# A change to a kernel

A Trainium2 kernel in Tile. Each change is traced through the code before it is run; then its result is given, and at the end why.

## The inputs

From the reference program:

~~~python
D_MODEL = 1024
BATCH = 1
SEQ = 128
DEPTH = 1
DEC_BATCH = 1
DEC_SEQ = 1024
PAST_LEN = 128
GRID_W = 64
N_HEADS = 8
N_KV_HEADS = 2
HEAD_DIM = 128
GROUP = N_HEADS // N_KV_HEADS
ATTN_WIDTH = N_HEADS * HEAD_DIM
KV_WIDTH = N_KV_HEADS * HEAD_DIM
POOL_WINDOWS = (2, 4, 8, 16)
N_POOL_GROUPS = 4
POOL_GROUP_DIM = 128
POOL_WIDTH = N_POOL_GROUPS * POOL_GROUP_DIM
IN_WIDTH = ATTN_WIDTH + 2 * KV_WIDTH + POOL_WIDTH + 2 * D_MODEL
SPLITS = (ATTN_WIDTH, ATTN_WIDTH + KV_WIDTH, ATTN_WIDTH + 2 * KV_WIDTH,
          ATTN_WIDTH + 2 * KV_WIDTH + POOL_WIDTH, ATTN_WIDTH + 2 * KV_WIDTH + POOL_WIDTH + D_MODEL)
D_FF = 2816
N_MOD = 9
ROPE_THETA = 10000.0
Q_BLOCK = 128
LN_EPS = 1e-6
RMS_EPS = 1e-6
ALPHA = (2.0 * DEPTH) ** 0.25
BETA = (8.0 * DEPTH) ** -0.25
kernel_name = "hybrid_flow_prefix_gqa_pool_macaron"
_drawn_inputs = setup_inputs
def setup_inputs(seed: int = 0) -> dict:
    key = jax.random.key(seed)
    ks = jax.random.split(key, 24)
    f32 = jnp.float32
    def nrm(k, shape, scale):
        return jax.random.normal(k, shape, f32) * scale
    return {
        'x_prompt': nrm(ks[0], (BATCH, SEQ, D_MODEL), 1.0),
        'x_sample': nrm(ks[1], (DEC_BATCH, DEC_SEQ, D_MODEL), 1.0),
        'cache_k': nrm(ks[2], (DEC_BATCH, DEPTH, PAST_LEN, N_KV_HEADS, HEAD_DIM), 1.0),
        'cache_v': nrm(ks[3], (DEC_BATCH, DEPTH, PAST_LEN, N_KV_HEADS, HEAD_DIM), 1.0),
        'c': nrm(ks[4], (DEC_BATCH, D_MODEL), 1.0),
        'c_ctx': nrm(ks[5], (D_MODEL,), 1.0),
        'w_mod': nrm(ks[6], (DEPTH, D_MODEL, N_MOD * D_MODEL), 0.1 * D_MODEL ** -0.5),
        'b_mod': nrm(ks[7], (DEPTH, N_MOD * D_MODEL), 0.01),
        'ln_g': 1.0 + nrm(ks[8], (DEPTH, 3, D_MODEL), 0.02),
        'ln_b': nrm(ks[9], (DEPTH, 3, D_MODEL), 0.02),
        'ffn1_w1': nrm(ks[10], (DEPTH, D_MODEL, 2 * D_FF), D_MODEL ** -0.5),
        'ffn1_w2': nrm(ks[11], (DEPTH, D_FF, D_MODEL), BETA * D_FF ** -0.5),
        'w_in': nrm(ks[12], (DEPTH, D_MODEL, IN_WIDTH), D_MODEL ** -0.5),
        'q_norm_g': 1.0 + nrm(ks[13], (DEPTH, HEAD_DIM), 0.02),
        'k_norm_g': 1.0 + nrm(ks[14], (DEPTH, HEAD_DIM), 0.02),
        'pool_w': nrm(ks[15], (DEPTH, N_POOL_GROUPS, POOL_GROUP_DIM, POOL_GROUP_DIM), POOL_GROUP_DIM ** -0.5),
        'pool_scale': 1.0 + nrm(ks[16], (DEPTH, POOL_WIDTH), 0.1),
        'w_up_attn': nrm(ks[17], (DEPTH, ATTN_WIDTH, D_MODEL), ATTN_WIDTH ** -0.5),
        'w_up_pool': nrm(ks[18], (DEPTH, POOL_WIDTH, D_MODEL), POOL_WIDTH ** -0.5),
        'w_out': nrm(ks[19], (DEPTH, D_MODEL, D_MODEL), BETA * D_MODEL ** -0.5),
        'ffn2_w1': nrm(ks[20], (DEPTH, D_MODEL, 2 * D_FF), D_MODEL ** -0.5),
        'ffn2_w2': nrm(ks[21], (DEPTH, D_FF, D_MODEL), BETA * D_FF ** -0.5),
    }
def setup_inputs(seed=0):
    import zlib
    import numpy as np
    out = dict(_drawn_inputs(seed))
    spreads = {}
    factors = {'cache_k': 8.0,
     'cache_v': 8.0,
     'c': 3.271,
     'b_mod': 3.966,
     'ffn1_w1': 5.971,
     'ffn1_w2': 5.94,
     'q_norm_g': 8.0,
     'k_norm_g': 8.213,
     'pool_w': 3.765,
     'pool_scale': 8.0,
     'w_up_attn': 8.0,
     'w_up_pool': 3.737,
     'w_out': 3.679,
     'ffn2_w1': 5.874,
     'ffn2_w2': 5.878}
    for name, (base, spread) in spreads.items():
        noise = np.random.default_rng([zlib.crc32(name.encode()), seed]).standard_normal(out[name].shape)
        drawn = base * np.exp(spread * noise) if base else spread * noise
        out[name] = __import__('jax').numpy.asarray(drawn.astype(out[name].dtype))
    for name, factor in factors.items():
        out[name] = (out[name] * factor).astype(out[name].dtype)
    return out
~~~

## The kernel

This version passes the check below. Parts that the changes do not touch are left out, as marked.

~~~python
from collections import deque
from contextlib import ExitStack
from functools import partial
import concourse.bass as bass
import concourse.tile as tile
from concourse import mybir
from concourse._compat import with_exitstack
from concourse.masks import make_identity
F32 = mybir.dt.float32
F32R = mybir.dt.float32r
BF16 = mybir.dt.bfloat16
AF = mybir.ActivationFunctionType
ALU = mybir.AluOpType
AX = mybir.AxisListType
P = 128
D = 1024
KC = 8
NF = 22
G = 3
GT = 384
NT = 1152
HD = 128
ALPHA = 2.0 ** 0.25
EPS = 1e-6
SCALE = float(HD) ** -0.5
WINDOWS = (2, 4, 8, 16)
CTX0 = 8
LAT0 = 8 + 128 + 16
PW = LAT0 + 1024 + 8
LAT, CTX = 0, 1
LAG = 3
DVE_KC = (1, 4, 6)
LATE = 3
ORDER = "SSSTVTVTV"
class Layer:
    def __init__(self, tc, a, ctx):
        self.tc, self.nc, self.a = tc, tc.nc, a
        self.side = deque()
        self.n = self.n_op = 0
        ep = ctx.enter_context
        self.const = ep(tc.tile_pool(name="const", bufs=1))
        self.ph = self.xs = self.hs = None
        self.feed = ep(tc.tile_pool(name="feed", bufs=1))
        self.mods = iter(())
        self.ps = ep(tc.tile_pool(name="ps", bufs=8, space=bass.MemoryType.PSUM))
        self.dram = ep(tc.tile_pool(name="dram", bufs=1, space=bass.MemoryType.DRAM))
    def name(self, s):
        self.n += 1
        return f"{s}_{self.n}"
    def add_side(self, gen):
        self.side.append(gen)
    def tick(self, n=1):
        for _ in range(n):
            while self.side:
                try:
                    next(self.side[0])
                    break
                except StopIteration:
                    self.side.popleft()
    def flush(self):
        while self.side:
            self.tick()
    def bank(self):
        return self.ps.tile([P, 512], F32, tag="w", name=self.name("w"))
    def xslot(self, shape=(P, 2, GT)):
        return self.xs.tile(list(shape), F32R, tag="x", name=self.name("x"), bufs=12)
    def qslot(self):
        return self.hs.tile([P, 2, GT], F32, tag="q", name=self.name("q"), bufs=12)
    def kvslot(self, dt=F32R, shape=(P, 2, GT)):
        return self.hs.tile(list(shape), dt, tag="kv", name=self.name("kv"), bufs=12)
    def t(self, shape, tag, dt=F32, bufs=2, pool=None):
        return (pool or self.ph).tile(list(shape), dt, tag=tag, name=self.name(tag), bufs=bufs)
    def split(self, hi, lo, src):
        self.nc.scalar.activation(hi, src, AF.Copy)
        self.nc.vector.tensor_tensor(lo, src, hi.bitcast(F32), ALU.subtract)
    def load(self, out, src):
        self.last_load = self.nc.sync.dma_start(out, src).ins
    def raw_tile(self):
        return self.feed.tile([P, D], F32, tag="raw", name=self.name("raw"), bufs=5)
    def raw(self, src, n=D):
        r = self.raw_tile()[:, :n]
        self.load(r if len(src.shape) == 2 else r.rearrange("p (a b) -> p a b", a=src.shape[1]), src)
        return r
    def weight(self, src, n=D):
        r = self.raw(src, n)
        hi, lo = self.opnd()[:, :n], self.opnd()[:, :n]
        self.split(hi, lo, r)
        return hi, lo
    def mm3(self, out, lhs, rhs, start, stop):
        (lh, ll), (rh, rl) = lhs, rhs
        mm = partial(self.nc.tensor.matmul, skip_group_check=True)
        mm(out, lhsT=lh, rhs=rh, start=start, stop=False)
        mm(out, lhsT=lh, rhs=rl, start=False, stop=False)
        mm(out, lhsT=ll, rhs=rh, start=False, stop=stop)
    def transpose(self, out, src):
        self.nc.tensor.transpose(out, src, self.ident)
    def rows(self, t):
        return slice(t * P, (t + 1) * P)
    def setup(self):
        nc, a, c = self.nc, self.a, self.const
        self.sil_t = c.tile([P, 2, KC], F32, tag="silt", name="silt")
        nc.sync.dma_start(self.sil_t, a["c_t"])
        self.ones = c.tile([1, P], F32, tag="gr", name="ones", bufs=1)
        nc.vector.memset(self.ones, 1.0)
        self.sil = [c.tile([P, D], F32, tag=f"sil{cond}", name=f"sil{cond}") for cond in range(2)]
        nc.scalar.activation(self.sil_t, self.sil_t, AF.Silu)
        self.bmod = c.tile([P, 72], F32, tag="bmod", name="bmod")
        nc.gpsimd.dma_start(self.bmod, a["b_mod"])
        self.ident = c.tile([P, P], F32, tag="ident", name="ident")
        make_identity(nc, self.ident)
        self.mhalf = c.tile([P, 16], F32, tag="mhalf", name="mhalf")
        nc.gpsimd.memset(self.mhalf, -0.5)
        self.mod = c.tile([P, 2, 72], F32, tag="mod", name="mod")
        self.modulators = [c.tile([P, 2, 2, KC], F32, tag=f"md{i}", name=f"md{i}") for i in range(3)]
        dd = lambda s, n: self.dram.tile(list(s), F32, tag=n, name=n)
# ... lines 116 to 121 left out
    def spread(self, cond, rows):
        for h, row in enumerate(rows):
            b = self.bank()
            self.nc.tensor.matmul(b, lhsT=self.ones, rhs=row[:1], start=True, stop=True)
            self.nc.scalar.activation(self.sil[cond][:, h * 512 : (h + 1) * 512], b, AF.Silu)
    def head_chunk(self, src):
        tag = "b2" if self.chunks < 8 else "b1"
        self.chunks += 1
        w = self.pools[tag].tile([P, D], F32, tag=tag, name=self.name("wm"), bufs=12 if tag == "b2" else 8)
        self.load(w if len(src.shape) == 2 else w.rearrange("p (a b) -> p a b", a=src.shape[1]), src)
        return w
    def junk(self):
        if "tmp" in self.pools:
            return self.pools["tmp"].tile([P, D], BF16, tag="tmp", name=self.name("junk"), bufs=6)
        return self.t([P, D], "junk", dt=BF16, bufs=1)
    def mod_block(self, b, src):
        nc = self.nc
        w = self.raw(src)
        for cond in range(2):
            junk = self.junk()
            nc.vector.scalar_tensor_tensor(
                junk, w, 1.0, self.sil[cond], ALU.mult, ALU.mult,
                accum_out=self.mod[:, cond, b : b + 1],
            )
            yield
    def shift_scale(self, i, kind, cond, ks, m):
        b = self.bmod[:, (3 * i + kind) * KC + ks.start : (3 * i + kind) * KC + ks.stop]
        o = self.modulators[i][:, kind, cond, ks]
        if kind == 0:
            self.nc.vector.tensor_tensor(o, m, b, ALU.add)
        else:
            self.nc.vector.scalar_tensor_tensor(o, m, 1.0, b, ALU.add, ALU.add)
    def mod_head(self, kc):
        nc, a = self.nc, self.a
        if kc in DVE_KC:
# ... lines 157 to 167 left out
        acc = self.bank()
# ... lines 169 to 184 left out
    def mod_part(self, part):
# ... lines 186 to 190 left out
        for cond in range(2):
# ... lines 192 to 194 left out
            else:
                gt = c.tile([P, KC], F32, tag="gt", name=self.name("gt"), bufs=2)
# ... lines 197 to 201 left out
                gr = c.tile([KC, P], F32, tag="gr", name=self.name("gr"), bufs=1)
                nc.scalar.activation(gr, b[:KC, :P], AF.Copy)
                nc.gpsimd.dma_start(self.gate_d[i][cond], gr)
        yield
    def modulate(self, slot, src, i, kc, g, m=None):
        m = self.raw_tile()[:, :GT] if m is None else m
        if g == 0:
            self.modulated(m[:, :P], src[:, :P], i, CTX, kc)
            self.modulated(m[:, P:], src[:, P:], i, LAT, kc)
        else:
            self.modulated(m, src, i, LAT, kc)
        self.split(slot[:, 0, :], slot[:, 1, :], m)
    def x_early(self, src, i, out, wait):
        t = lambda tag, n: self.pools["xr"].tile([P, n], F32, tag=tag, name=self.name(tag), bufs=2)
        def load(q):
            r = t("xr", 768)
            self.nc.gpsimd.dma_start(r.rearrange("p (a b) -> p a b", a=3), src[0][:, :, q * 256 : (q + 1) * 256])
            return r
        r = [load(0), load(1)]
        for _ in range(wait):
# ... lines 222 to 233 left out
    def x_from_dram(self, src, i, g, out):
        for q in range(4):
            r = self.raw(src[g][:, :, q * 256 : (q + 1) * 256], 768)
            for k in range(2):
                b = self.bank()
                for t in range(3):
                    self.transpose(b[:, t * P : (t + 1) * P], r[:, t * 256 + k * P : t * 256 + (k + 1) * P])
                s = self.xslot()
                self.modulate(s, b[:, :GT], i, 2 * q + k, g)
                out.append(s)
                yield
    def norm_consts(self, i, pool):
        nc, a = self.nc, self.a
        lg = self.t([P, D], "lg", bufs=1, pool=pool)
        lb = self.t([P, D], "lb", bufs=1, pool=pool)
        with self.tc.issue_after(self.last_load):
            nc.sync.dma_start(lg, a["ln_g"][i].partition_broadcast(P))
            nc.sync.dma_start(lb, a["ln_b"][i].partition_broadcast(P))
        return lg, lb
    def norm_gates(self, i, pool):
        out = []
        for cond in range(2):
            t = self.t([P, D], f"gate{cond}", bufs=1, pool=pool)
            flat = self.gate_d[i][cond].rearrange("k p -> (k p)")
            self.nc.sync.dma_start(t, flat.partition_broadcast(P))
            out.append(t)
        return out
    def residual_norm(self, g, acc, *args):
        for j in range(3):
            yield from self.norm_tile(3 * g + j, (acc[0][j], acc[1][j]), *args)
    def norm_tile(self, t, acc, gates, aff, res_of, dst):
# ... lines 265 to 277 left out
        nc.vector.scalar_tensor_tensor(y, res, ALPHA, y, ALU.mult, ALU.add, accum_out=mu)
        nc.vector.tensor_scalar(mu, mu, -1.0 / D, None, ALU.mult)
        nc.scalar.activation(res, y, AF.Square, bias=mu, accum_out=rs)
        nc.gpsimd.tensor_scalar(rs, rs, 1.0 / D, EPS, ALU.mult, ALU.add)
# ... lines 282 to 288 left out
    def open_pools(self, stack, name, tags):
        tile_pool = lambda t: self.tc.tile_pool(name=f"{name}_{t}", bufs=1, reuse_waits="tile")
        self.pools = {t: stack.enter_context(tile_pool(t)) for t in tags}
        self.ph = None
    def opnd(self):
        self.n_op += 1
        if "op2" in self.pools and self.n_op % 4 == 0:
            return self.pools["op2"].tile([P, 1024], F32R, tag="op2", name=self.name("op"), bufs=2)
        return self.pools["op"].tile([P, 1024], F32R, tag="op", name=self.name("op"), bufs=self.op_bufs)
    def tsum(self):
        return self.pools["ts"].tile([P, 2, 512], F32, tag="ts", name=self.name("ts"), bufs=2)
    def tmp(self):
        return self.pools["tmp"].tile([P, 512], F32, tag="tmp", name=self.name("tmp"), bufs=6)
    def pc(self, dt=F32):
        bufs = 8 if "xm" in self.pools else 12
        return self.pools["pc"].tile([P, 512], dt, tag="pc", name=self.name("pc"), bufs=bufs)
    def xm(self, dt=F32):
        return self.pools["xm"].tile([P, 512], dt, tag="xm", name=self.name("xm"), bufs=4)
    def parted(self, src, tag, bufs):
        t = self.pools[tag].tile([P, 2, 512], F32R, tag=tag, name=self.name(tag), bufs=bufs)
        self.split(t[:, 0, :], t[:, 1, :], src)
        return t[:, 0, :], t[:, 1, :]
    def wide(self, src, n=1024):
        if n == 512:
            o = self.opnd()
            hi, lo = o[:, :512], o[:, 512:]
        else:
            hi, lo = self.opnd(), self.opnd()
        self.split(hi, lo, src)
        return hi, lo
    def flat(self, t):
        return t.rearrange("p a b -> p (a b)")
    def modulated(self, out, src, i, cond, kc):
        md = self.modulators[i]
        self.nc.scalar.activation(
            out, src, AF.Identity, bias=md[:, 0, cond, kc : kc + 1], scale=md[:, 1, cond, kc : kc + 1]
        )
    def piece_place(self, n, kc):
        if n == 0 and kc < 4 and "xm" in self.pools:
            return self.xm()
        if n == 0 and kc >= 4:
            if "b2" not in self.pools:
                return self.raw_tile()[:, :512]
            return self.pools["b2"].tile([P, 512], F32, tag="b2", name=self.name("xp"), bufs=12)
        return self.pc()
    def piece_input(self, n, kc):
        m = self.piece_place(n, kc)
        self.nc.sync.dma_start(m, self.a["x_l"][n, kc])
        self.modulated(m, m, 0, LAT, kc)
        return m
    def piece_dram(self, n, kc):
        r = self.raw(self.x2_d[1 + n][:, :, kc * P : (kc + 1) * P], 512)
        b = self.bank()
        for t in range(4):
            self.transpose(b[:, t * P : (t + 1) * P], r[:, t * P : (t + 1) * P])
        m = self.piece_place(n, kc)
        self.modulated(m, b, 2, LAT, kc)
        return m
    def first_operand(self, piece, kc):
        m = piece(0, kc)
        self.first.append(m)
        self.A["A11" if kc < 4 else "A12"].append(self.parted(m, "ax", 8))
    def open_early(self, right):
        right.close()
        tile_pool = lambda t: self.tc.tile_pool(name=f"up2_{t}", bufs=1, side="right", reuse_waits="tile")
        for t in ("ax", "xm"):
            self.pools[t] = right.enter_context(tile_pool(t))
        self.begin_operands()
        def gen():
            for kc in range(KC):
                self.first_operand(self.piece_dram, kc)
                yield
        self.add_side(gen())
    def begin_operands(self):
        self.first = []
        self.A = {n: [] for n in ("A11", "A12", "A22", "S1", "S2", "S3", "S4")}
    def sum_operands(self, piece, k):
        tt = self.nc.vector.tensor_tensor
        s, r = piece(1, k), piece(1, k + 4)
        tt(s, s, r, ALU.add)
        self.A["S1"].append(self.parted(s, "b1", 8))
        return s, r
    def next_operand(self, k, s, r):
        self.nc.vector.tensor_tensor(s, s, self.first[k], ALU.subtract)
        self.A["S2"].append(self.parted(s, "b1", 8))
    def last_operands(self, k, s, r):
        tt = self.nc.vector.tensor_tensor
        x = self.first[k + 4]
        tt(x, x, s, ALU.subtract)
        self.A["S4"].append(self.parted(x, "b2", 12))
        tt(s, r, s, ALU.subtract)
        self.A["S3"].append(self.parted(s, "b2", 12))
        self.A["A22"].append(self.parted(r, "b2", 12))
    def ctx_x(self, x, i, kcs):
        for kc in kcs:
            m = self.pc()[:, :P]
            self.modulated(m, x[kc], i, CTX, kc)
            ks = slice(kc % 4 * P, (kc % 4 + 1) * P)
            self.split(self.xc[kc // 4][0][:, ks], self.xc[kc // 4][1][:, ks], m)
    def ctx_up(self, b, w, kc, n):
        hi, lo = self.wide(self.raw(w, 2 * n), 2 * n)
        ks = slice(kc % 4 * P, (kc % 4 + 1) * P)
        xh, xl = self.xc[kc // 4]
        for s in range(2):
            ns = slice(s * n, (s + 1) * n)
            self.mm3(b[s][:, :n], (xh[:, ks], xl[:, ks]), (hi[:, ns], lo[:, ns]), kc == 0, kc == KC - 1)
            yield
    def ctx_ffn(self, i, x, w1c, w1t, w2):
        nc = self.nc
        place = self.xm if "xm" in self.pools else self.pc
        self.xc = [(place(F32R), place(F32R)) for _ in range(2)]
        x()
        yield
        acc = None
        for c in range(6):
            n = 256 if c == 5 else 512
            banks = [self.bank(), self.bank()]
            for kc in range(KC):
                yield from self.ctx_up(banks, w1t[kc] if c == 5 else w1c[c, kc], kc, n)
            h = self.pc()
            nc.scalar.activation(h[:, :n], banks[0][:, :n], AF.Silu)
            nc.vector.tensor_tensor(h[:, :n], h[:, :n], banks[1][:, :n], ALU.mult)
            yield
            if acc is None:
                acc = [self.bank(), self.bank()]
            b = self.bank()
            for j in range(n // P):
                self.transpose(b[:, j * P : (j + 1) * P], h[:, j * P : (j + 1) * P])
            hh, hl = self.pc(F32R), self.pc(F32R)
            self.split(hh[:, :n], hl[:, :n], b[:, :n])
            yield
            for j in range(n // P):
                f = 4 * c + j
                js = slice(j * P, (j + 1) * P)
                hi, lo = self.wide(self.raw(w2[f]))
                for d in range(2):
                    ds = slice(d * 512, (d + 1) * 512)
                    self.mm3(acc[d], (hh[:, js], hl[:, js]), (hi[:, ds], lo[:, ds]), f == 0, f == NF - 1)
                    yield
        for d in range(2):
            o = self.pc()
            nc.scalar.activation(o, acc[d], AF.Copy)
            nc.gpsimd.dma_start(self.fc_d[i][:, d * 512 : (d + 1) * 512], o)
            yield
    def up_unit(self, b, name, w, k, start, stop):
        ks = slice(k * P, (k + 1) * P)
        self.mm3(b, (w[0][:, ks], w[1][:, ks]), self.A[name][k], start, stop)
    def up_prod(self, b, name, w, start, ticks=1):
        for k in range(4):
            self.up_unit(b, name, w, k, start and k == 0, k == 3)
        self.tick(ticks)
        if name in ("A12", "S2", "A22"):
            next(self.mods, None)
    def keep_h(self, m, n, h, h_d):
        f, kh = m % 11, m // 11
        self.nc.gpsimd.dma_start(h_d[f // 2][:, 2 * kh + n, f % 2, :], h)
# ... lines 445 to 459 left out
    def up_pair(self, m, w1, h_d):
        nc = self.nc
        add, sub = (partial(nc.vector.tensor_tensor, op=o) for o in (ALU.add, ALU.subtract))
        halves = lambda t: (t[:, :512], t[:, 512:])
        ra, rb = self.raw(w1[2 * m]), self.raw(w1[2 * m + 1])
        (b11, b21), (b12, b22) = halves(ra), halves(rb)
        hi, lo = self.wide(ra)
        Y = self.bank()
        self.up_prod(Y, "A11", (hi[:, :512], lo[:, :512]), True)
        s1 = self.tmp()
        nc.scalar.activation(s1, Y, AF.Copy)
        yield
        t = self.tsum()
        sub(t[:, 0, :], b12, b11)
        sub(t[:, 1, :], b22, t[:, 0, :])
        t12 = self.wide(self.flat(t))
        Z = self.bank()
        self.up_prod(Z, "A12", (hi[:, 512:], lo[:, 512:]), True, 2 if m < 15 else 1)
        add(s1, Z, s1)
        nc.scalar.activation(s1, s1, AF.Silu)
        yield
        w22 = self.wide(b22, 512)
        X = self.bank()
        self.up_prod(X, "S1", [halves(w)[0] for w in t12], True)
        s5 = self.tmp()
        nc.scalar.activation(s5, X, AF.Copy)
        yield
        sub(b11, t[:, 1, :], b11)
        sub(b21, b21, t[:, 1, :])
        t34 = self.wide(ra)
        self.up_prod(Y, "S2", [halves(w)[1] for w in t12], False, 2)
        u2 = self.tmp()
        nc.scalar.activation(u2, Y, AF.Copy)
        yield
        self.up_prod(X, "S4", w22, False)
        add(u2, X, u2)
        nc.vector.tensor_tensor(u2, u2, s1, ALU.mult)
        self.keep_h(m, 0, u2, h_d)
        yield
        self.up_prod(Y, "S3", [halves(w)[0] for w in t34], False)
        add(s5, Y, s5)
        yield
        self.up_prod(Y, "A22", [halves(w)[1] for w in t34], False)
        sa = self.tmp()
        nc.scalar.activation(sa, Y, AF.Silu)
        nc.vector.tensor_tensor(s5, s5, sa, ALU.mult)
        self.keep_h(m, 1, s5, h_d)
        self.h_sums(m, u2, s5, h_d)
        yield
    def lead_half(self, w1, ab, p, row):
        return w1[2 * p + ab][:, row * 512 : (row + 1) * 512]
    def lead_prod(self, b, name, w, start):
        for k in range(4):
            self.up_unit(b, name, w, k, start and k == 0, k == 3)
    def lead_first(self, w1, norm):
        W = [self.wide(self.raw(self.lead_half(w1, 0, p, 0), 512), 512) for p in range(4)]
        Y = []
        for p in range(4):
            if p == 2:
                for _ in norm:
                    pass
            Y.append(self.bank())
            self.lead_prod(Y[p], "A11", W[p], True)
        return Y
    def lead(self, w1, h_d, piece, make, Y=None):
# ... lines 525 to 527 left out
        R = range(4)
        half = partial(self.lead_half, w1)
        part = lambda ab, p, row: self.raw(half(ab, p, row), 512)
        prod = self.lead_prod
        def ready(kc):
            make(kc)
            self.first_operand(piece, kc)
        def second(p, b, whole):
            if whole:
                prod(b, "A12", W2[p], True)
            add(s1[p], b, s1[p])
            nc.scalar.activation(s1[p], s1[p], AF.Silu)
        S = []
        if Y is None:
            ready(0)
            W = [self.wide(part(0, p, 0), 512) for p in R]
            Y = [self.bank() for p in R]
            for kc in range(4):
                ready(kc + 1)
                if kc == 2:
                    W2 = [self.wide(part(0, p, 1), 512) for p in R]
                for p in R:
                    self.up_unit(Y[p], "A11", W[p], kc, kc == 0, kc == 3)
            s1 = [self.tmp() for p in R]
            for p in R:
                copy(s1[p], Y[p])
            Z = [self.bank() for p in range(2)]
            for k in range(4):
                if k < 3:
                    ready(5 + k)
                if k >= 2:
                    S += [self.sum_operands(piece, j) for j in (2 * k - 4, 2 * k - 3)]
                for p in range(2):
                    self.up_unit(Z[p], "A12", W2[p], k, k == 0, k == 3)
            for p in R:
                second(p, Z[p] if p < 2 else self.bank(), p >= 2)
        else:
            W2 = [self.wide(part(0, p, 1), 512) for p in R]
            s1 = [self.tmp() for p in R]
            for p in R:
                copy(s1[p], Y[p])
            for p in R:
                second(p, self.bank(), True)
            self.first[4:] = [piece(0, 4 + k) for k in R]
            S = [self.sum_operands(piece, k) for k in R]
        ts = [self.tsum() for _ in range(2)]
        T = [ts[p // 2][:, p % 2, :] for p in R]
        X, s5 = [], []
        for p in R:
            r = self.raw_tile()
            for ab in range(2):
                self.load(r[:, ab * 512 : (ab + 1) * 512], half(ab, p, 0))
            sub(T[p], r[:, 512:], r[:, :512])
            X.append(self.bank())
            prod(X[p], "S1", self.wide(T[p], 512), True)
            self.next_operand(p, *S[p])
        for p in R:
            r = part(1, p, 1)
            sub(T[p], r, T[p])
            prod(Y[p], "S2", self.wide(T[p], 512), False)
            self.last_operands(p, *S[p])
        for p in R:
            s5.append(self.pc())
            copy(s5[p], X[p])
            u2 = self.tmp()
            copy(u2, Y[p])
            prod(X[p], "S4", self.wide(part(1, p, 1), 512), False)
            add(u2, X[p], u2)
            nc.vector.tensor_tensor(u2, u2, s1[p], ALU.mult)
            self.keep_h(p, 0, u2, h_d)
        for p in R:
            r = part(0, p, 0)
            sub(r, T[p], r)
            prod(Y[p], "S3", self.wide(r, 512), False)
            add(s5[p], Y[p], s5[p])
            r = part(0, p, 1)
            sub(r, r, T[p])
            prod(Y[p], "A22", self.wide(r, 512), False)
            sa = self.tmp()
            nc.scalar.activation(sa, Y[p], AF.Silu)
            nc.vector.tensor_tensor(s5[p], s5[p], sa, ALU.mult)
            self.keep_h(p, 1, s5[p], h_d)
    def up(self, w1, h_d):
        cur = self.up_pair(4, w1, h_d)
        next(cur), next(cur)
        for m in range(4, NF):
            nxt = self.up_pair(m + 1, w1, h_d) if m + 1 < NF else iter(())
            for _ in range(3):
                next(cur)
            next(nxt, None)
            next(cur)
            next(nxt, None)
            next(cur)
            cur = nxt
    def down(self, i, w2, h_d, norms, order, half, last):
# ... lines 623 to 625 left out
        ops = lambda: self.pools["so"].tile([P, 1024], F32R, tag="so", name=self.name("so"), bufs=12 if last else 6)
        where = {"M1": 0, "M2": 2, "M4": 3, "M6": 4, "M5": 5, "M3": 6, "M7": 7}
        chain = [None] * len(groups)
        def left(name, g):
            c = groups[g][1]
            r = self.pools["sr"].tile([P, 1024], F32, tag="sr", name=self.name("sr"), bufs=4 if last else 3)[:, : c * 512]
            self.load(r.rearrange("p (a b) -> p a b", a=c), h_d[g][:, where[name], :c, :])
            hi, lo = ops()[:, : c * 512], ops()[:, : c * 512]
            self.split(hi, lo, r)
            return hi, lo
        def weights(f, c, kh, cols):
            r = self.raw_tile()
            for j in range(c):
                self.load(r[:, j * 512 : (j + 1) * 512], w2[11 * kh + f + j][:, cols * 512 : (cols + 1) * 512])
            return r[:, : c * 512]
        def right(name, g):
# ... lines 642 to 644 left out
            if name == "M5":
                t = self.t([P, 1024], "tc", bufs=6, pool=self.pools["tc"])[:, :n]
                sub(t, weights(f, c, 0, 1), r)
                chain[g] = r = t
# ... lines 649 to 658 left out
            return hi, lo
        def unit(acc, S, T, c, j, first, end):
            js = lambda k: slice(k * 512 + j * P, k * 512 + (j + 1) * P)
            for k in range(c):
                ks = slice(k * 512, (k + 1) * 512)
                self.mm3(acc[j], (S[0][:, js(k)], S[1][:, js(k)]), (T[0][:, ks], T[1][:, ks]), first and k == 0, end and k == c - 1)
        def product(name, acc, start, done, tail=2, ticks=1):
            kept = []
            for g, (f, c) in enumerate(groups):
                S, T = left(name, g), right(name, g)
# ... lines 669 to 681 left out
        Y = [self.bank() for _ in range(4)]
        X = [self.bank() for _ in range(4)]
# ... lines 684 to 690 left out
        def done2(j):
            copy(y2[j][:, 0, :], Y[j])
            self.add_side(norm(half[1] + j, y2[j]))
        product("M4", Y, False, done2)
        product("M3", X, False, lambda j: add(y1[j][:, 1, :], X[j], y1[j][:, 1, :]), ticks=3)
        Z = [self.bank() for _ in range(4)]
        def done1(j):
            if last and j == 3:
                finish(Z[j])
                return
            add(y1[j][:, 0, :], Z[j], y1[j][:, 0, :])
            g = norm(half[0] + j, y1[j])
            if last:
                for _ in g:
                    pass
            else:
                self.add_side(g)
# ... lines 708 to 713 left out
    def ctx_sum(self, i):
        y = self.t([P, 2, 512], "yc", bufs=1, pool=self.pools["in"])
        with self.tc.issue_after(self.last_load):
            self.nc.sync.dma_start(self.flat(y), self.fc_d[i])
        return y
    def norms(self, i, res_of, dst):
# ... lines 720 to 726 left out
        def residual(t):
            if not last_stage(i):
                res = self.t([P, D], "res", bufs=2, pool=self.pools["in"])
                nc.gpsimd.dma_start(res, res_of(t))
                return res
            res = self.t([P, D], "tc", bufs=6, pool=self.pools["tc"])
            with self.tc.issue_after(self.last_load):
                nc.sync.dma_start(res, res_of(t))
            return res
        def small(n):
            return self.t([P, 1], n, pool=self.pools.get("sm"))
# ... lines 738 to 760 left out
        def norm(t, y):
# ... lines 762 to 768 left out
            nc.vector.scalar_tensor_tensor(y, res, ALPHA, y, ALU.mult, ALU.add, accum_out=mu)
            nc.vector.tensor_scalar(mu, mu, -1.0 / D, None, ALU.mult)
            nc.scalar.activation(res, y, AF.Square, bias=mu, accum_out=rs)
            nc.gpsimd.tensor_scalar(rs, rs, 1.0 / D, EPS, ALU.mult, ALU.add)
# ... lines 773 to 780 left out
    def ffn(self, i, head, res_of, dst, order, half, beside=None, begun=None):
# ... lines 782 to 784 left out
        with ExitStack() as st:
            if begun:
                keep, Y, below = begun
                st.callback(below)
                self.open_pools(st, "up" + s, ("op2", "ts", "b1", "tmp", "pc", "b2"))
                self.pools.update(keep)
            else:
                Y = None
                self.op_bufs = 8
                self.open_pools(st, "up" + s, ("tmp", "pc", "op", "ts", "b1", "ax", "b2"))
                self.begin_operands()
            piece, make, ctx_x, mods = head()
            self.lead(a["w1_" + s], h_d, piece, make, Y)
            self.mods = mods
            self.add_side(self.ctx_ffn(i // 2, ctx_x, a["w1c_" + s], a["w1t_" + s], a["w2_" + s]))
            self.up(a["w1_" + s], h_d)
            self.flush()
            for _ in self.mods:
                pass
        if beside:
            beside()
        with ExitStack() as st:
            self.open_pools(st, "down" + s, ("tc", "xr", "y", "in", "so", "op", "sr", "rest") if i == 0 else ("op", "sr", "tc", "rest", "in", "y", "so", "sm"))
            self.op_bufs = 6 if i == 0 else 12
            self.ph = self.pools["rest"]
            self.down(i // 2, a["w2_" + s], h_d, lambda: self.norms(i, res_of, dst), order, half, last_stage(i))
    def head_input(self):
        nc, a = self.nc, self.a
        def ctx_x():
            for q in range(4):
                x = self.pc()
                nc.sync.dma_start(x[:, :256], a["x_c"][q])
                self.ctx_x({q: x[:, :P], q + 4: x[:, P:256]}, 0, (q, q + 4))
        def mods():
            for part in range(2, 5):
                yield from self.mod_part(part)
        self.chunks = 0
        rows = [self.pc() for _ in range(4)]
        for h, row in enumerate(rows):
            nc.sync.dma_start(row[:1], a["c_rows"][h // 2][:, h % 2 * 512 : (h % 2 + 1) * 512])
        def make(kc):
            if kc == 0:
                self.spread(0, rows[:2])
            self.mod_head(kc)
            if kc == 0:
                self.spread(1, rows[2:])
        return self.piece_input, make, ctx_x, mods()
    def head_dram(self):
        def ctx_x():
            r = self.raw(self.x2_d[0])
            for k in range(0, KC, 4):
                b = self.bank()
                for j in range(4):
                    self.transpose(b[:, j * P : (j + 1) * P], r[:, (k + j) * P : (k + j + 1) * P])
                self.ctx_x({k + j: b[:, j * P : (j + 1) * P] for j in range(4)}, 2, range(k, k + 4))
        return self.piece_dram, lambda kc: None, ctx_x, self.mod_part(8)
    def x2_of(self, t):
        return self.x2_d[0] if t == 0 else self.x2_d[1 + (t - 1) // 4][:, (t - 1) % 4]
    def down_unit(self, acc, w, lhs, j, first, last):
        js = slice(j * P, (j + 1) * P)
        for part, wi, f, l in ((0, 0, first, False), (0, 1, False, False), (1, 0, False, last)):
            for h in range(2):
                self.nc.tensor.matmul(
                    acc[h][j], lhsT=lhs[:, part, js], rhs=w[wi][:, h * 512 : (h + 1) * 512], start=f, stop=l
                )
    def group_down(self, units, lhs):
        acc = [[self.bank() for _ in range(3)] for _ in range(2)]
        n = units.shape[0]
        for kc in range(n):
            w = self.weight(units[kc])
            self.tick()
            for j in range(3):
                self.down_unit(acc, w, lhs[kc], j, kc == 0, kc == n - 1)
        return acc
    def mixer_in(self, first, pool):
# ... lines 860 to 862 left out
        self.kc_T = pool.tile([P, 2, P], F32, tag="kcT", name="kcT")
        self.vc = [pool.tile([P, 256], F32R, tag=f"vc{i}", name=f"vc{i}") for i in range(2)]
        with tc.tile_pool(name="pq", bufs=2, reuse_waits="tile") as pq:
            self.ph = pq
            qg = pq.tile([P, 2, HD], F32, tag="qg", name="qg", bufs=1)
# ... lines 868 to 873 left out
            ck = pq.tile([P, 2, P], F32, tag="kvs", name="ck")
            nc.sync.dma_start(ck, a["cache_k"])
            self.split(self.kT[0][0][:, :, :P], self.kT[0][1][:, :, :P], ck)
            cv = pq.tile([P, 256], F32, tag="kvs", name="cv")
# ... lines 878 to 887 left out
    def rope_table(self, t, w, qg, pq):
        nc = self.nc
        cs = self.t([P, 2, 64], "cs", pool=pq)
        nc.scalar.dma_start(cs, self.a["rope"][:, t])
        tb = self.t([P, 4, 64], "tb", pool=pq)
        for k, (trig, half) in enumerate(((0, 0), (1, 1), (1, 0), (0, 1))):
            nc.gpsimd.tensor_tensor(tb[:, k, :], cs[:, trig, :], qg[:, w, half * 64 : half * 64 + 64], ALU.mult)
        return tb
    def rms_scale(self, ss, n, scale):
        nc = self.nc
        r = self.t([P, 8], "rr")
        nc.gpsimd.tensor_scalar(r[:, :n], ss, 1.0 / HD, EPS, ALU.mult, ALU.add)
        nc.gpsimd.tensor_tensor(r[:, :n], r[:, :n], self.mhalf[:, :n], ALU.pow)
        if scale != 1.0:
            nc.gpsimd.tensor_scalar(r[:, :n], r[:, :n], scale, None, ALU.mult)
        return r[:, :n]
    def rope(self, x, o, tb, nh, pq):
        nc = self.nc
        bc = lambda k: tb[:, k, :].unsqueeze(1).broadcast_to([P, nh, 64])
        x1, x2 = x[:, :, :64], x[:, :, 64:]
        for dst, y1, y2, k, op in ((o[:, :, :64], x1, x2, 0, ALU.subtract), (o[:, :, 64:], x1, x2, 2, ALU.add)):
            tt = self.t([P, 8, 64], "rt", pool=pq, bufs=1)[:, :nh, :]
            nc.vector.tensor_tensor(dst, y1, bc(k), ALU.mult)
            nc.vector.tensor_tensor(tt, y2, bc(k + 1), ALU.mult)
            nc.vector.tensor_tensor(dst, dst, tt, op)
    def staggered(self, chain, turn):
        out = [chain(0)]
        yield
        out.append(chain(1))
        yield
        yield from turn(0, out[0])
        out.append(chain(2))
        yield
        yield from turn(1, out[1])
        yield from turn(2, out[2])
# ... lines 923 to 943 left out
        def turn(j, kr):
            b = self.bank()
            for h in range(2):
                self.transpose(b[:, h * P : (h + 1) * P], kr[:, h, :])
            src = b[:, :256].rearrange("p (h t) -> p h t", h=2)
            if g == 0 and j == 0:
                nc.scalar.activation(self.kc_T, src, AF.Copy)
            else:
                js = slice(j * P, (j + 1) * P)
                self.split(self.kT[g][0][:, :, js], self.kT[g][1][:, :, js], src)
            yield
        yield from self.staggered(chain, turn)
    def queries(self, g, acc, qg, pq):
# ... lines 957 to 972 left out
        def turn(j, qr):
            for h in range(2):
                b = self.bank()
                for k in range(4):
                    self.transpose(b[:, k * P : (k + 1) * P], qr[:, 4 * h + k, :])
                for s in range(2):
                    nc.scalar.activation(
                        self.q[g][2 * h + s][:, :, j * P : (j + 1) * P],
                        b[:, 256 * s : 256 * s + 256].rearrange("p (h t) -> p h t", h=2), AF.Copy,
                    )
                yield
        yield from self.staggered(chain, turn)
    def feature_block(self, w, xT, paced=True):
        wh, wl = self.weight(w)
        acc = self.bank()
        for kc in range(KC):
            if kc == 2:
                self.tick()
            if kc == 5 and paced:
                next(self.mods, None)
            ks = slice(kc * P, (kc + 1) * P)
            x = xT[kc]
            self.mm3(acc[:, :GT], (wh[:, ks], wl[:, ks]), (x[:, 0, :], x[:, 1, :]), kc == 0, kc == KC - 1)
        return acc
    def project(self, g, xT, qg, pq, nxt):
        nc, a = self.nc, self.a
        def pin(i):
            acc = self.feature_block(a["w_pin"][i], xT, g > 0)
            dst = self.pin[i]
            if g == 0:
                nc.scalar.activation(dst[:, CTX0 : CTX0 + P], acc[:, :P], AF.Copy)
                nc.scalar.activation(dst[:, LAT0 : LAT0 + 256], acc[:, P:GT], AF.Copy)
            else:
                o = LAT0 + g * GT - P
                nc.scalar.activation(dst[:, o : o + GT], acc[:, :GT], AF.Copy)
        for i in range(4 if g + 1 < G else 4 - LATE):
            pin(i)
        def keyvals():
            kv = [self.bank() for _ in range(3)]
            for u in range(4):
                wh, wl = self.weight(a["w_kv"][u])
                self.tick()
                for k2 in range(2):
                    kc = 2 * u + k2
                    ws = slice(k2 * 512, (k2 + 1) * 512)
                    for j in range(3):
                        js = slice(j * P, (j + 1) * P)
                        self.mm3(kv[j], (xT[kc][:, 0, js], xT[kc][:, 1, js]), (wh[:, ws], wl[:, ws]), kc == 0, kc == KC - 1)
            self.add_side(self.keys(g, kv, qg, pq))
        def gate(d):
            sg = self.t([P, 2, GT], "sg")
            for s in range(2):
                acc = self.feature_block(a["w_gate"][2 * d + s], xT, g > 0 or d > 0)
                nc.scalar.activation(sg[:, s, :], acc[:, :GT], AF.Sigmoid)
            nc.gpsimd.dma_start(self.sg_d[g][d], sg.rearrange("p a b -> p (a b)"))
        if g + 1 < G:
            for d in range(KC):
                gate(d)
                if d == 3:
                    keyvals()
            self.side.appendleft(self.x_from_dram(self.x1_d, 1, g + 1, nxt))
            acc = self.group_down(a["w_q"], xT)
            while len(nxt) < KC:
                self.tick()
            self.add_side(self.queries(g, acc, qg, pq))
        else:
            gate(0)
            gate(1)
            keyvals()
            acc = self.group_down(a["w_q"], xT)
            self.add_side(self.queries(g, acc, qg, pq))
            for d in range(2, KC):
                gate(d)
            def late():
                for i in range(4 - LATE, 4):
                    pin(i)
                    yield
            self.late = late()
    def pooling(self, pool):
        nc, a = self.nc, self.a
        pwh, pwl = self.weight(a["pool_w"], 4 * P)
        psc = pool.tile([P, 4], F32, tag="psc", name="psc")
        nc.sync.dma_start(psc, a["pool_scale"])
        edge = pool.tile([P, 4, 16], F32, tag="edge", name="edge")
# ... lines 1057 to 1137 left out
    def scores(self, t, hp, s, qh, ql):
# ... lines 1139 to 1141 left out
        S = []
# ... lines 1143 to 1161 left out
    def probs(self, s, pr, pT):
        for c in range(G):
            b = self.bank()
            for j in range(3):
                self.transpose(b[:, j * P : (j + 1) * P], pr[:, c, j * P : (j + 1) * P])
            ph, pl = pT[c]
            self.split(ph[:, :, s, :], pl[:, :, s, :], b[:, :GT].rearrange("p (j t) -> p j t", j=3))
            yield
# ... lines 1170 to 1187 left out
    def attention(self, pool):
# ... lines 1189 to 1192 left out
        def start(k):
            if k >= len(pairs):
                return
            t, hp = pairs[k]
            g, j = divmod(t, 3)
            qh = self.t([P, 2, P], "qh", dt=F32R, pool=self.mix)
            ql = self.t([P, 2, P], "ql", dt=F32R, pool=self.mix)
            self.split(qh, ql, self.q[g][hp][:, :, j * P : (j + 1) * P])
            st[k] = [qh, ql, None]
# ... lines 1202 to 1205 left out
        V = nothing
        for n in range(n2 + LAG + 2):
# ... lines 1208 to 1210 left out
            S = T = nothing
            if n < n2:
                S = self.scores(*pairs[k], s, st[k][0], st[k][1])
            m = n - LAG
            if 0 <= m < n2:
# ... lines 1216 to 1218 left out
                T = self.probs(sm, pr.pop(m), st[km][2])
            m = n - LAG - 2
            if m >= 0 and m % 2 == 0:
                V = self.values(*pairs[m // 2], st.pop(m // 2)[2])
# ... lines 1223 to 1239 left out
        for kc in range(KC):
# ... lines 1241 to 1262 left out
    def run(self):
# ... lines 1264 to 1267 left out
        def beside():
            self.xs = right.enter_context(tc.tile_pool(name="xs", bufs=1, side="right", reuse_waits="tile"))
# ... lines 1270 to 1276 left out
        Y = self.mixer(x, right)
        def below(*_):
            right.close()
            mix.close()
        self.ffn(2, self.head_dram, self.x2_of, lambda t: a["y"][self.rows(t)], None, (1, 5), begun=(self.pools, Y, below))
    def mixer(self, x, right):
        tc, a = self.tc, self.a
        with tc.tile_pool(name="pin", bufs=1, reuse_waits="tile") as pool, tc.tile_pool(
            name="hs", bufs=1, reuse_waits="tile"
        ) as self.hs:
            self.pin = [pool.tile([P, PW], F32, tag=f"pin{i}", name=f"pin{i}") for i in range(4)]
            self.q = [[self.qslot() for _ in range(4)] for _ in range(G)]
            with tc.tile_pool(name="mix", bufs=1, reuse_waits="tile") as mix:
                self.mix = mix
                def mods():
                    for part in (5, 6):
                        yield from self.mod_part(part)
                self.mods = mods()
                self.mixer_in(x, mix)
                with tc.tile_pool(name="at", bufs=1, reuse_waits="tile") as ap:
                    self.ph = ap
                    self.attention(ap)
            with tc.tile_pool(name="uo", bufs=1, reuse_waits="tile") as ap:
# ... lines 1300 to 1315 left out
def last_stage(i):
    return i == 2
@with_exitstack
def layer_kernel(ctx: ExitStack, tc: tile.TileContext, a):
    Layer(tc, a, ctx).run()
_OUTS = {"y": (NT, D), "new_k": (P, 256), "new_v": (P, 256)}
# ... lines 1322 to 1325 left out
    def cols(w, nb):
        k = w.shape[0] // P
        return con(w.reshape(k, P, nb, P).transpose(2, 1, 0, 3)).reshape(nb, P, k * P)
    def paired(w):
        b = cols(w, w.shape[1] // P)
        n = b.shape[0] // 2
        return con(b.reshape(2, n, P, -1).transpose(1, 0, 2, 3)).reshape(2 * n, P, -1)
    def chunks(w, at, n, width):
        b = w.reshape(KC, P, 2, -1)[..., at : at + n * width].reshape(KC, P, 2, n, width)
        return con(b.transpose(3, 0, 1, 2, 4)).reshape(n, KC, P, 2 * width)
# ... lines 1336 to 1392 left out
def kernel(**inputs):
# ... lines 1394 to 1397 left out
    a = {k: nc.dram_tensor(k, v.shape, F32, kind="ExternalInput").ap() for k, v in arrays.items()}
    for k, shape in _OUTS.items():
        a[k] = nc.dram_tensor(k, shape, F32, kind="ExternalOutput").ap()
# ... lines 1401 to 1411 left out
~~~

## The check

Each version is built for the chip and then run in the instruction-level simulator with its race detector on. The run must end, and the outputs must be finite and agree with the reference within bounds. A version can fail by a data race, a semaphore race, a deadlock, NaN or inf, wrong values, a read of memory that it has not written, or a refusal by the build. The simulator fills memory that was never written with NaN and refuses most reads of bytes that still belong to an earlier tile. Tile gives a tile its slot at its first write; tiles of one tag take their slots in the order in which the code first writes them, while other ready work may be reordered; a deadlock over slots is found when the kernel is built.

## Change 1, to the kernel above

~~~diff
--- before.py
+++ after.py
@@ -304,8 +304,10 @@
         return self.pools["pc"].tile([P, 512], dt, tag="pc", name=self.name("pc"), bufs=bufs)
     def xm(self, dt=F32):
         return self.pools["xm"].tile([P, 512], dt, tag="xm", name=self.name("xm"), bufs=4)
-    def parted(self, src, tag, bufs):
-        t = self.pools[tag].tile([P, 2, 512], F32R, tag=tag, name=self.name(tag), bufs=bufs)
+    def part_place(self, tag, bufs):
+        return self.pools[tag].tile([P, 2, 512], F32R, tag=tag, name=self.name(tag), bufs=bufs)
+    def parted(self, src, tag, bufs, t=None):
+        t = self.part_place(tag, bufs) if t is None else t
         self.split(t[:, 0, :], t[:, 1, :], src)
         return t[:, 0, :], t[:, 1, :]
     def wide(self, src, n=1024):
@@ -324,11 +326,9 @@
             out, src, AF.Identity, bias=md[:, 0, cond, kc : kc + 1], scale=md[:, 1, cond, kc : kc + 1]
         )
     def piece_place(self, n, kc):
-        if n == 0 and kc < 4 and "xm" in self.pools:
-            return self.xm()
-        if n == 0 and kc >= 4:
-            if "b2" not in self.pools:
-                return self.raw_tile()[:, :512]
+        if n == 0 and "b2" not in self.pools:
+            return self.raw_tile()[:, :512]
+        if n == 0 and (kc >= 4 or "xm" in self.pools):
             return self.pools["b2"].tile([P, 512], F32, tag="b2", name=self.name("xp"), bufs=12)
         return self.pc()
     def piece_input(self, n, kc):
@@ -375,9 +375,10 @@
         tt = self.nc.vector.tensor_tensor
         x = self.first[k + 4]
         tt(x, x, s, ALU.subtract)
+        early = self.part_place("b2", 12) if "xm" in self.pools else None
         self.A["S4"].append(self.parted(x, "b2", 12))
         tt(s, r, s, ALU.subtract)
-        self.A["S3"].append(self.parted(s, "b2", 12))
+        self.A["S3"].append(self.parted(s, "b2", 12, early))
         self.A["A22"].append(self.parted(r, "b2", 12))
     def ctx_x(self, x, i, kcs):
         for kc in kcs:
@@ -405,7 +406,7 @@
             banks = [self.bank(), self.bank()]
             for kc in range(KC):
                 yield from self.ctx_up(banks, w1t[kc] if c == 5 else w1c[c, kc], kc, n)
-            h = self.pc()
+            h = self.tmp() if c == 0 and "xm" in self.pools else self.pc()
             nc.scalar.activation(h[:, :n], banks[0][:, :n], AF.Silu)
             nc.vector.tensor_tensor(h[:, :n], h[:, :n], banks[1][:, :n], ALU.mult)
             yield
@@ -538,7 +539,8 @@
             add(s1[p], b, s1[p])
             nc.scalar.activation(s1[p], s1[p], AF.Silu)
         S = []
-        if Y is None:
+        begun = Y is not None
+        if not begun:
             ready(0)
             W = [self.wide(part(0, p, 0), 512) for p in R]
             Y = [self.bank() for p in R]
@@ -568,19 +570,31 @@
                 copy(s1[p], Y[p])
             for p in R:
                 second(p, self.bank(), True)
-            self.first[4:] = [piece(0, 4 + k) for k in R]
-            S = [self.sum_operands(piece, k) for k in R]
+            self.tick(18)
         ts = [self.tsum() for _ in range(2)]
         T = [ts[p // 2][:, p % 2, :] for p in R]
         X, s5 = [], []
-        for p in R:
+        def first_sum(p):
             r = self.raw_tile()
             for ab in range(2):
                 self.load(r[:, ab * 512 : (ab + 1) * 512], half(ab, p, 0))
             sub(T[p], r[:, 512:], r[:, :512])
-            X.append(self.bank())
-            prod(X[p], "S1", self.wide(T[p], 512), True)
-            self.next_operand(p, *S[p])
+            return self.wide(T[p], 512)
+        if begun:
+            W = [first_sum(p) for p in R]
+            X = [self.bank() for p in R]
+            for k in R:
+                S.append(self.sum_operands(piece, k))
+                for p in R:
+                    self.up_unit(X[p], "S1", W[p], k, k == 0, k == 3)
+            self.first = [piece(0, k) for k in range(KC)]
+            for k in R:
+                self.next_operand(k, *S[k])
+        else:
+            for p in R:
+                X.append(self.bank())
+                prod(X[p], "S1", first_sum(p), True)
+                self.next_operand(p, *S[p])
         for p in R:
             r = part(1, p, 1)
             sub(T[p], r, T[p])
@@ -607,6 +621,8 @@
             nc.scalar.activation(sa, Y[p], AF.Silu)
             nc.vector.tensor_tensor(s5[p], s5[p], sa, ALU.mult)
             self.keep_h(p, 1, s5[p], h_d)
+            if begun:
+                self.tick(3)
     def up(self, w1, h_d):
         cur = self.up_pair(4, w1, h_d)
         next(cur), next(cur)
@@ -794,9 +810,13 @@
                 self.open_pools(st, "up" + s, ("tmp", "pc", "op", "ts", "b1", "ax", "b2"))
                 self.begin_operands()
             piece, make, ctx_x, mods = head()
+            context = self.ctx_ffn(i // 2, ctx_x, a["w1c_" + s], a["w1t_" + s], a["w2_" + s])
+            if begun:
+                self.add_side(context)
             self.lead(a["w1_" + s], h_d, piece, make, Y)
             self.mods = mods
-            self.add_side(self.ctx_ffn(i // 2, ctx_x, a["w1c_" + s], a["w1t_" + s], a["w2_" + s]))
+            if not begun:
+                self.add_side(context)
             self.up(a["w1_" + s], h_d)
             self.flush()
             for _ in self.mods:
@@ -997,7 +1017,7 @@
     def project(self, g, xT, qg, pq, nxt):
         nc, a = self.nc, self.a
         def pin(i):
-            acc = self.feature_block(a["w_pin"][i], xT, g > 0)
+            acc = self.feature_block(a["w_pin"][i], xT, False)
             dst = self.pin[i]
             if g == 0:
                 nc.scalar.activation(dst[:, CTX0 : CTX0 + P], acc[:, :P], AF.Copy)
~~~

### Trace

1. The diff, hunk by hunk.
- `part_place` is split out of `parted`, which gains an optional ready tile. The tags are ax, b1 and b2.
- `piece_place`: with n == 0 and no b2 pool, every kc now takes a raw tile (5 slots). With b2 open, kc >= 4, or any kc when xm exists, takes b2. xm is no longer used for pieces.
- `last_operands`: with xm open, the S3 tile object is created before S4's split.
- `ctx_ffn`: h of c == 0 goes to tmp (6 slots) when xm exists.
- `lead`: in the begun case, `self.tick(18)` replaces the early pieces and sums. A new order follows: four W, four X banks, then for each k one `sum_operands` and four `up_unit`. After that all eight first pieces are remade and `next_operand` runs. `self.tick(3)` is added to the last loop.
- `ffn`: the context generator is queued before `lead` when begun.
- `project`: `pin` is never paced, so fewer steps of `self.mods` are taken there.

2. `part_place`. Does creating `early` before S4 change the slot order? A slot is given at first write. `early` is first written by the split in `self.parted(s, "b2", 12, early)`, after S4's split, so the order remains S4, S3, A22. The new argument changes no order.

3. b2 occupancy in the begun case. `self.first = [piece(0, k) for k in range(KC)]` takes 8 of 12 slots. `next_operand` reads `first[0..3]`, after which those four are dead. `last_operands(0)`: 4 x tiles live, S4 makes 5, x[4] is then dead, S3 and A22 give 3 + 3 = 6. At p = 3: 9 parts and one x make 10, S4 makes 11, x leaves (10), S3 and A22 make 12. This fits.

4. `piece_place` in `open_early`. Do raw tiles kept in `self.first` hold slots? `first_operand` appends m and splits it into ax. The only readers of `self.first` are `next_operand` and `last_operands`, and the begun branch rebinds the list before both. Each raw tile therefore ends at its split. The four xm slots are free for `self.xc`, which takes exactly four F32R tiles.

5. `tick(18)`, provided that the context generator is at the front of the side queue. The first tick fills `xc` through `x()`: one raw tile and two transient banks. Ticks 2 to 17 are the 8 × 2 yields of `ctx_up` for c = 0, into two banks. Tick 18 writes h and multiplies by `banks[1]`, so both banks are dead at its end. In tmp, four s1 and one h give 5 of 6. The `pc` tiles of `ctx_x` are dead after their splits. Nothing sticks here.

6. PSUM over the new S1 loop. `bank()` gives `[P, 512]` F32, 2 KiB, from `ps` with `bufs=8`. The Trainium skill's PSUM page gives 8 banks of 2 KiB in a partition, so there is no ninth.
Which banks are live when the loop begins? Y[0..3] hold A11: `lead_first`, the printed producer, fills four. `copy(s1[p], Y[p])` reads them, but `prod(Y[p], "S2", ..., False)` later writes the same tiles with start False, and S3 and A22 follow. All four Y banks stay occupied. The four A12 banks from `second(p, self.bank(), True)` end at `add(s1[p], b, s1[p])`.

7. k = 0. `X = [self.bank() for p in R]` only names tiles; none holds a slot yet. `self.sum_operands(piece, 0)` calls `piece(1, 0)` and `piece(1, 4)`. In this case `piece` is `piece_dram` (`head_dram` returns it), which does `b = self.bank()`, four transposes into it and `self.modulated(m, b, 2, LAT, kc)`. Y plus two transient banks make 6. Then `up_unit(X[p], "S1", W[p], 0, True, False)` for p = 0..3 first writes X[0..3]: 4 + 4 = 8 banks occupied.

8. k = 1. `sum_operands(piece, 1)` calls `piece_dram(1, 1)`, whose first transpose is the first write of a new w tile. Can any of the eight be released first?
- X[0..3]: their next writes are `up_unit(X[p], "S1", W[p], 1, ...)`, reading `self.A["S1"][1]`. That part is split from s, the sum of the two pieces still to be transposed through the new bank. Later `copy(s5[p], X[p])` and the S4 product also keep X.
- Y[0..3]: the next writer is the S2 product, which needs `self.A["S2"]`. `next_operand` makes that after the whole k loop, from s of every k. Y's release comes later still, after A22 and its Silu.

9. Could reordering save it by writing the k = 1 transposes before some X? Tiles of one tag are first written in code order, and X[0..3] come before this b. X[0..3] hold their slots first, and b stands ninth with eight live holders. The cycle closes: b waits for a bank; X needs S1[1]; S1[1] needs b; Y needs S2, which is behind the same loop.

10. Is this order taken in ffn1 also? There `begun` is False: the sums are made in the Z loop, and `piece_input` reads x_l by DMA with no bank. The other branch runs `prod(X[p], "S1", first_sum(p), True)` after all sums. In the old begun path `S = [self.sum_operands(piece, k) for k in R]` also stood before any X, with Y + 2 banks at most. So only the new begun branch holds X open across transposes.

11. Remaining places. pc: eight s and r tiles fill its 8 slots by k = 3, with c = 0's h in tmp, so pc itself does not overflow. W: four `wide(..., 512)` are four op tiles, as W2 had. b1: S1 and S2 take 8 of 8. The last loop's `tick(3)`: the first writes a transient b and hh, hl in pc beside four s5, 6 of 8; acc takes two banks after X is dead. That closes on counts, though the build never gets past step 8.

12. `pin` with paced False takes fewer steps of `self.mods`; where the mixer drains the rest is among lines left out, and so is not judged.

13. Weighing. The slot cycle rests on printed lines: eight w slots, four Y and four X accumulators still open, and a transpose bank asked for at k = 1 that X's own accumulation needs. It occurs on every schedule and is found when the kernel is built, before any value is computed. The forecast is a deadlock over PSUM slots.

Verdict before the run: it deadlocks (chance of passing: 3 in 100).

### Result

The version deadlocked.

~~~text
DeadlockException: Deadlock detected!
Tile raw_3368_17465 (needed by I-17466, InstDMACopy from kernel.py::77) is waiting for a slot of tag 'raw' of pool 'feed' (bufs=5); all of that tag's slots are held by raw_3351_17388, raw_3354_17397, raw_3358_17422, raw_3361_17431, raw_3365_17456.
Tile w_3352_17390 (needed by I-17391, InstMatmult from kernel.py::96) is waiting for a slot of tag 'w' of pool 'ps' (bufs=8); all of that tag's slots are held by w_3256_16965, w_3257_16978, w_3270_17036, w_3271_17049, w_3340_17350, w_3341_17351, w_3342_17352, w_3343_17353.
If the tiles on a line above must be live at the same time, raise bufs= for their tag or give some of them another tag.
  line 1421, in kernel: with tile.TileContext(nc, schedule_with_timeline_sim=True) as tc:
~~~

## Trying a fix

Step 8 found it: w_3352 is the bank of piece_dram(1, 1); w_3256, w_3257, w_3270, w_3271 are Y and w_3340 to w_3343 are X. The five raw holders are later pieces queued behind it. The remade first pieces need banks before eight accumulators too.

~~~diff
--- before.py
+++ after.py
@@ -586,7 +586,9 @@
             for k in R:
                 S.append(self.sum_operands(piece, k))
-                for p in R:
+                for p in range(2):
                     self.up_unit(X[p], "S1", W[p], k, k == 0, k == 3)
             self.first = [piece(0, k) for k in range(KC)]
+            for p in range(2, 4):
+                prod(X[p], "S1", W[p], True)
             for k in R:
                 self.next_operand(k, *S[k])
~~~

Four Y and two X banks leave two for the transposes of all sums and first pieces; X[2] and X[3] take them only afterwards, and no bank is requested again before X dies. W[2] and W[3] stay live longer, but all four were already held through the loop. pc peaks at 8 and b2 at 12, without slack. Left-out mixer lines and the earlier context in up remain the risk; passing is likely. Chance of passing: 80 in 100.

The patched version passed the check.

The run confirms that two X banks beside Y leave enough for the transposes of the sums and of all eight first pieces; the patched version was not run on a chip. The patch cures the fault. It gives up interleaving the S1 products of `X[2]` and `X[3]` with the sums.

"The five raw holders are later pieces" is false: `raw_3351` is the row of `piece_dram(1, 1)` itself, so four are later.

## Why change 1 failed

The rule comes from the code and the check's text: `bank()` draws tag `w` with `bufs=8`, tiles of one tag are first written in code order, and an accumulator keeps its bank until its last reader. A bank for making operands must therefore fit beside the open accumulators that wait for those operands. Before the change the sums stood before any X, and `self.first` was complete by then, so no transpose in `lead` waited behind X.

On a chip. The build stops while the instructions are being ordered, so no program exists and nothing reaches a chip.

The trace in hindsight. The trace's forecast was right. Steps 6 to 9 decided it.

False: step 10, "Y + 2 banks at most": the old path only guarantees that Y leaves 8 - 4 = 4 banks, so four transpose banks may be open. Step 10 also, "only the new begun branch holds X open across transposes", is true within `lead` only: `up_pair` keeps X open while its ticks run `ctx_ffn` transposes, though X does not depend on them. Step 11, "four op tiles": of four consecutive `opnd()` calls one goes to `op2`, so three. Step 8, "the two pieces still to be transposed through the new bank": `piece_dram(1, 5)` draws a bank of its own, so only `piece_dram(1, 1)` goes through that one; the cycle stands all the same.

Missed: the transposes of the eight `self.first` pieces after X, which step 3 counted only in b2; the patched version runs them before `X[2]` and `X[3]`. Step 5 assumes the queue's front. The 68 names between the last Y and the first X fit it: 26 for W2, `s1`, the A12 banks, `ts` and W, and 42 for eighteen steps of the context. Step 12 rests on left-out lines.

To carry over. When accumulation is interleaved with production of its operands, count the accumulators that are still open when a production step asks for its bank, plus that bank. If the sum exceeds the tag's `bufs` and none of those accumulators can close before that production, the build deadlocks.
